# A change to a kernel

A Trainium2 kernel in Tile. Each change is traced through the code before it is run; then its result is given, and at the end why.

## The inputs

From the reference program:

~~~python
D_MODEL = 1024
BATCH = 1
SEQ = 2048
DEPTH = 1
GLA_HEADS = 4
GLA_DK = 64
GLA_DV = 128
GLA_KEY_W = GLA_HEADS * GLA_DK
GLA_VAL_W = GLA_HEADS * GLA_DV
GLA_GATE_RANK = 16
GLA_GATE_NORMALIZER = 16.0
GLA_CHUNK = 64
POOL_GROUPS = 4
POOL_WINDOWS = (2, 4, 8, 16)
POOL_W = D_MODEL // 2
POOL_GW = POOL_W // POOL_GROUPS
IN_WIDTHS = (GLA_KEY_W, GLA_KEY_W, GLA_VAL_W, GLA_VAL_W, GLA_GATE_RANK, POOL_W, D_MODEL, D_MODEL)
D_IN = sum(IN_WIDTHS)
N_GROUPS = 4
EXPERTS_PER_GROUP = 8
N_EXPERTS = N_GROUPS * EXPERTS_PER_GROUP
TOP_K_IN_GROUP = 2
D_EXPERT = 256
MOE_BLOCK = 128
NORM_EPS = 1e-6
kernel_name = "hybrid_gla_pool_hmoe_block"
_drawn_inputs = setup_inputs
def setup_inputs(seed: int = 0) -> dict:
    key = jax.random.key(seed)
    ks = jax.random.split(key, 24)
    L, D = DEPTH, D_MODEL
    nrm = lambda k, shape, s: jax.random.normal(k, shape, jnp.float32) * s
    return {
        "x": nrm(ks[0], (BATCH, SEQ, D), 1.0),
        "norm1_g": 1.0 + nrm(ks[1], (L, D), 0.05),
        "w_in": nrm(ks[2], (L, D, D_IN), D ** -0.5),
        "w_alpha_up": nrm(ks[3], (L, GLA_GATE_RANK, GLA_KEY_W), GLA_GATE_RANK ** -0.5),
        "b_alpha": nrm(ks[4], (L, GLA_KEY_W), 0.1),
        "gla_norm_g": 1.0 + nrm(ks[5], (L, GLA_VAL_W), 0.05),
        "w_gla_branch": nrm(ks[6], (L, GLA_VAL_W, D), GLA_VAL_W ** -0.5),
        "pool_w": nrm(ks[7], (L, POOL_GROUPS, POOL_GW, POOL_GW), POOL_GW ** -0.5),
        "pool_scale": 1.0 + nrm(ks[8], (L, POOL_W), 0.05),
        "w_pool_branch": nrm(ks[9], (L, POOL_W, D), POOL_W ** -0.5),
        "w_out": nrm(ks[10], (L, D, D), D ** -0.5),
        "norm2_g": 1.0 + nrm(ks[11], (L, D), 0.05),
        "w_router_group": nrm(ks[12], (L, D, N_GROUPS), D ** -0.5),
        "b_router_group": nrm(ks[13], (L, N_GROUPS), 0.01),
        "w_router_expert": nrm(ks[14], (L, N_GROUPS, D, EXPERTS_PER_GROUP), D ** -0.5),
        "b_router_expert": nrm(ks[15], (L, N_GROUPS, EXPERTS_PER_GROUP), 0.01),
        "w_exp_gate": nrm(ks[16], (L, N_EXPERTS, D, D_EXPERT), D ** -0.5),
        "w_exp_up": nrm(ks[17], (L, N_EXPERTS, D, D_EXPERT), D ** -0.5),
        "w_exp_down": nrm(ks[18], (L, N_EXPERTS, D_EXPERT, D), D_EXPERT ** -0.5),
        "norm_f_g": 1.0 + nrm(ks[19], (D,), 0.05),
    }
def setup_inputs(seed=0):
    import zlib
    import numpy as np
    out = dict(_drawn_inputs(seed))
    spreads = {}
    factors = {'b_router_group': 6.509, 'b_router_expert': 4.598}
    for name, (base, spread) in spreads.items():
        noise = np.random.default_rng([zlib.crc32(name.encode()), seed]).standard_normal(out[name].shape)
        drawn = base * np.exp(spread * noise) if base else spread * noise
        out[name] = __import__('jax').numpy.asarray(drawn.astype(out[name].dtype))
    for name, factor in factors.items():
        out[name] = (out[name] * factor).astype(out[name].dtype)
    return out
~~~

## The kernel

This version passes the check below. Parts that the changes do not touch are left out, as marked.

~~~python
from contextlib import ExitStack
import numpy as np
import concourse.bass as bass
from concourse import mybir
F32 = mybir.dt.float32
F16 = mybir.dt.float16
BF16 = mybir.dt.bfloat16
I32 = mybir.dt.int32
AF = mybir.ActivationFunctionType
OP = mybir.AluOpType
AX = mybir.AxisListType
PSUM = bass.MemoryType.PSUM
D = 1024
KT = 8
TB = 512
TT = TB // 128
NE = 32
RW = 56
CAP = 128 + RW
PW = 1024
EPS = 1e-6
WSC = 64.0
ASC = 16.0
# ... lines 24 to 40 stand in the diff
        self.pp = e(tc.tile_pool(name="pp", bufs=1, space=PSUM))
        self.mix = ExitStack()
        m = self.mix.enter_context
        self.early = ExitStack()
        self.ce = self.early.enter_context(tc.tile_pool(name="ce", bufs=1))
# ... lines 46 to 54 stand in the diff
        return self.pp.tile([128, 512], F32, name="acc", bufs=4)
    def aux(self):
        return self.pp.tile([128, 512], F32, name="aux", bufs=4)
    def auxh(self):
        return self.pp.tile([128, 1024], F16, name="auxh", tag="aux", bufs=4)
    def consts(self):
        nc, cp, A = self.nc, self.cp, self.A
        V, S, P = nc.vector, nc.scalar, nc.gpsimd
        self.g1 = self.ce.tile([128, D], F32, name="g1r")
        nc.sync.dma_start(self.g1, A["g1r"].to_broadcast([128, D]))
        V.tensor_scalar(self.g1, self.g1, ASC, None, op0=OP.mult)
        self.mhalf = cp.tile([128, 16], F32, name="mhalf")
# ... lines 67 to 69 left out
        self.ident = cp.tile([128, 128], F32, name="ident")
        V.tensor_scalar(self.ident, dif, 0.0, None, op0=OP.is_equal)
        self.identh = cp.tile([128, 128], F16, name="identh")
        V.tensor_copy(self.identh, self.ident)
    def consts2(self):
        nc, cp, A = self.nc, self.cp, self.A
        V, S, P = nc.vector, nc.scalar, nc.gpsimd
        dif = self.dif
        self.cst = cp.tile([128, 10], F32, name="cst")
        nc.sync.dma_start(self.cst, A["cst"])
        self.caus = self.ce.tile([128, 128], I32, name="caus")
        V.tensor_scalar(self.caus, dif, 0.0, None, op0=OP.is_ge)
        self.tri = self.cx.tile([128, 128], BF16, name="tri")
        V.tensor_scalar(self.tri, dif, 0.0, None, op0=OP.is_gt)
        self.onesb = cp.tile([128, 128], BF16, name="onesb")
        V.memset(self.onesb, 1.0)
        self.rmask = self.ce.tile([128, TB], BF16, name="rmask")
# ... lines 87 to 97 stand in the diff
        t1 = cp.tile([128, 16], F32, name="t1")
        P.iota(t1, pattern=[[1, 16]], base=1, channel_multiplier=0, allow_small_or_imprecise_dtypes=True)
        self.ratio = cp.tile([128, 4, 16], F32, name="ratio")
# ... lines 101 to 106 left out
        self.wau = self.ce.tile([128, 256], F32, name="wau")
        nc.sync.dma_start(self.wau, A["wau"])
        self.wa = self.small_split("wa", A["wa"], 256)
        self.pw = self.small_split("pw", A["pw"], 512)
        self.wr = self.small_split("wr", A["wr"], 288)
        self.brow = self.cx.tile([128, 36], F32, name="brow")
        nc.sync.dma_start(self.brow, A["brow"].to_broadcast([128, 36]))
        self.St = [[self.ce.tile([128, 256], F32, name=f"S{p}{i}") for i in range(2)] for p in range(2)]
# ... lines 115 to 117 left out
        self.sT = [self.ce.tile([128, 512], F32, name=f"sT{i}") for i in range(2)]
        for i in range(2):
            P.memset(self.sT[i], 0.0)
        self.halo = cp.tile([128, 4, 16], F32, name="halo")
        V.memset(self.halo, 0.0)
        self.nsc = 0
        self.route_consts()
# ... lines 125 to 173 stand in the diff
        if dma:
            for i in range(2):
                getattr(nc, self.TQ).dma_start(dst(i), hh[i], transpose=True)
            return
        for i in range(2):
            pt = self.auxh()
            for k in range(KT):
                nc.tensor.transpose(pt[:, k * 128:(k + 1) * 128], hh[i][:, k * 128:(k + 1) * 128], self.identh)
            p3 = pt.rearrange("p (k t) -> p k t", k=KT)
            if i == 0:
                nc.scalar.activation(dst(i), p3, AF.Copy)
            else:
                nc.vector.tensor_copy(dst(i), p3)
    def x_load(self, b, t):
# ... lines 188 to 201 stand in the diff
        rhs = rhs or self.hT
        n = len(rhs)
        for k in range(n):
            for i, (a, c) in enumerate(self.PASSES):
                nc.tensor.matmul(ps, w(a, k), rhs[k][:, c], start=k == 0 and i == 0, stop=k == n - 1 and i == 2)
    def chunk(self, i):
        w = self.wsplit(self.A["wm"][i])
        return lambda a, k: w[:, a, k * 128:(k + 1) * 128]
    def p1a(self):
        nc = self.nc
        hT = self.hTn
        pa = self.aux()
        seq = [(k, a, c) for k in range(KT) for a, c in self.PASSES]
        for n, (k, a, c) in enumerate(seq):
            j = n % 4
            nc.tensor.matmul(pa[32 * j:32 * j + 32, :], self.wa[a][:, k * 32:(k + 1) * 32], hT[k][:, c],
                             start=n < 4, stop=n >= len(seq) - 4, tile_position=(0, 32 * j))
        asb = self.tmp()
# ... lines 220 to 226 stand in the diff
        for p in range(2):
            z = self.aux()
            nc.tensor.matmul(z, self.wau[:, p * 128:(p + 1) * 128], asb, start=True, stop=True)
            zs.append(z)
        for p in range(2):
            z = zs[p]
            ba = self.ba[:, p:p + 1]
            e = self.tmp()
            nc.scalar.activation(e, z, AF.Abs, bias=ba)
            nc.scalar.activation(e, e, AF.Exp, scale=-1.0)
            nc.scalar.activation(e, e, AF.Ln, bias=1.0)
            la = self.tmp()
            nc.vector.tensor_scalar(la, z, ba, 0.0, op0=OP.add, op1=OP.min)
            nc.vector.tensor_tensor(la, la, e, op=OP.subtract)
# ... lines 241 to 247 stand in the diff
            s = 1.0 / 16.0
            nc.scalar.activation(E[0], d, AF.Exp, scale=s)
            nc.scalar.activation(E[1], d, AF.Exp, scale=-s)
            nc.scalar.activation(E[2], B, AF.Exp, scale=s)
            d = self.tmp()
            d3 = d.rearrange("p (s t) -> p s t", s=TT)
            nc.vector.tensor_tensor(d3, B3, B3[:, :, 127:128].to_broadcast([128, TT, 128]), op=OP.subtract)
            nc.scalar.activation(E[3], d, AF.Exp, scale=-s)
            dec = self.xe.tile([128, TT, 1], F32, name="dec", bufs=4)
            nc.vector.tensor_copy(dec, E[2].rearrange("p (s t) -> p s t", s=TT)[:, :, 127:128])
            self.E.append(E)
            self.dec.append(dec)
    def p2q(self, p):
        nc = self.nc
        E = self.E[p]
        ps = self.acc()
        self.proj(self.chunk(Q0 + p), ps)
        qs = DSC * 0.125
        nc.vector.scalar_tensor_tensor(E[0], ps, qs, E[0], op0=OP.mult, op1=OP.mult)
        nc.vector.scalar_tensor_tensor(E[2], ps, qs, E[2], op0=OP.mult, op1=OP.mult)
    def p2k(self, p):
        nc = self.nc
        E = self.E[p]
        ps = self.acc()
        self.proj(self.chunk(K0 + p), ps)
        nc.vector.scalar_tensor_tensor(E[3], ps, DSC, E[3], op0=OP.mult, op1=OP.mult)
        nc.vector.scalar_tensor_tensor(E[1], ps, DSC, E[1], op0=OP.mult, op1=OP.mult)
    def p2t(self, p):
        nc = self.nc
# ... lines 277 to 283 stand in the diff
        nc = self.nc
        for k in range(KT):
            for i, (a, c) in enumerate(self.PASSES):
                nc.tensor.matmul(ps, lhs[k][:, c, t * 128:(t + 1) * 128], w[k // 2][:, a, (k % 2) * 512:(k % 2 + 1) * 512],
                                 start=k == 0 and i == 0, stop=k == KT - 1 and i == 2)
# ... lines 289 to 305 stand in the diff
        par = self.nsc % 2
        S0 = [self.St[p][par] for p in range(2)]
        S1 = [self.St[p][1 - par] for p in range(2)]
# ... lines 309 to 311 left out
        pq = [self.aux(), self.aux()]
        for p in range(2):
            for h in range(2):
                r = slice(h * 64, (h + 1) * 64)
                nc.tensor.matmul(pq[h][:, p * 128:(p + 1) * 128], self.E[p][1][r, c], self.E[p][0][r, c], start=True,
# ... lines 317 to 327 left out
        for p in range(2):
            for h in range(2):
                r = slice(h * 64, (h + 1) * 64)
                q = slice(h * 128, (h + 1) * 128)
                nc.vector.scalar_tensor_tensor(S1[p][r, q], S0[p][r, q], self.dec[p][r, s, :],
                                               pi[r, p * 128:(p + 1) * 128], op0=OP.mult, op1=OP.add)
        return S0, sT
    def gla_b(self, s, S0, sT):
        nc = self.nc
        c = slice(s * 128, (s + 1) * 128)
        v = self.v[s]
        po = self.aux()
        for p in range(2):
            nc.tensor.matmul(po[:, p * 256:(p + 1) * 256], self.E[p][2][:, c], S0[p], start=True, stop=False)
# ... lines 342 to 365 stand in the diff
        w = 2 << g
# ... lines 367 to 373 stand in the diff
        if b == 0:
# ... lines 375 to 429 stand in the diff
        nc = self.nc
        if t == 0:
            self.L = self.x2.tile([128, TT, 36], F32, name="L", bufs=1)
        pl = self.aux()
        for k in range(KT):
            for i, (a, c) in enumerate(self.PASSES):
                nc.tensor.matmul(pl[:, :36], h2[a][:, k], self.wr[c][:, k * 36:(k + 1) * 36],
                                 start=k == 0 and i == 0, stop=k == KT - 1 and i == 2)
        nc.vector.scalar_tensor_tensor(self.L[:, t], pl[:, :36], DSC, self.brow, op0=OP.mult, op1=OP.add)
# ... lines 439 to 490 stand in the diff
        def logits(t):
            self.logits(t, h2[t])
        def mm(t, hf):
# ... lines 494 to 500 stand in the diff
            s, n = self.weights(0), self.weights(1)
            for i in (0, 1, 3, 4):
                self.split1(s, i)
# ... lines 504 to 522 stand in the diff
            logits(3)
            self.route(b, 2, 1)
            self.route(b, 3, 1)
            self.mid.close()
            self.mq = self.ctx.enter_context(self.tc.tile_pool(name="mq", bufs=1))
            self.gf = self.mq.tile([128, D], F32, name="gfr")
            self.nc.sync.dma_start(self.gf, self.A["gfr"].to_broadcast([128, D]))
            for i in (2, 5):
# ... lines 531 to 552 stand in the diff
    def route_consts(self):
        nc, cp = self.nc, self.cp
        V, P = nc.vector, nc.gpsimd
        self.c32 = cp.tile([128, 32], F32, name="c32")
        P.iota(self.c32, pattern=[[-1, 32]], base=32, channel_multiplier=0, allow_small_or_imprecise_dtypes=True)
        self.i32 = cp.tile([128, 32], F32, name="i32")
        P.iota(self.i32, pattern=[[1, 32]], base=0, channel_multiplier=0, allow_small_or_imprecise_dtypes=True)
        self.tok1 = cp.tile([128, self.NTT], F32, name="tok1")
        P.iota(self.tok1, pattern=[[128, self.NTT]], base=1, channel_multiplier=1, allow_small_or_imprecise_dtypes=True)
        self.slot = cp.tile([128, 256], F32, name="slot")
# ... lines 563 to 585 left out
    def rt(self, shape, dt=F32):
# ... lines 587 to 593 left out
        nc.vector.tensor_reduce(m, x, axis=AX.X, op=OP.max)
        k = self.rt(shape)
        nc.vector.tensor_tensor(k, x, m.to_broadcast(shape), op=OP.is_equal)
        nc.vector.tensor_tensor(k, k, cnt[:, None, :].to_broadcast(shape), op=OP.mult)
        m2 = self.rt(shape[:2] + [1])
        nc.vector.tensor_reduce(m2, k, axis=AX.X, op=OP.max)
        oh = self.rt(shape)
        nc.vector.tensor_tensor(oh, k, m2.to_broadcast(shape), op=OP.is_equal)
        return oh, m
    def route(self, b, t0=0, TT=TT):
        nc = self.nc
        V, S = nc.vector, nc.scalar
        L = self.L[:, t0:t0 + TT]
# ... lines 607 to 618 left out
        V.tensor_tensor(ohb, oh1, oh2, op=OP.add)
# ... lines 620 to 635 left out
        V.tensor_tensor(d, gl, gm.to_broadcast([128, TT, 4]), op=OP.subtract)
        e, f = self.rt([128, TT, 4]), self.rt([128, TT, 4])
        S.activation(e, d, AF.Sigmoid)
        S.activation(f, d, AF.Sigmoid, scale=-1.0)
        V.reciprocal(f, f)
        V.tensor_tensor(e, e, f, op=OP.mult)
        pg = self.rt([128, TT, 1])
        V.tensor_reduce(pg, e, axis=AX.X, op=OP.add)
        V.reciprocal(pg, pg)
        dl = self.rt([128, TT, 1])
        V.tensor_tensor(dl, m1, m2, op=OP.subtract)
        w2 = self.rt([128, TT, 2])
        S.activation(w2[:, :, 0:1], dl, AF.Sigmoid)
        self.end = [S.activation(w2[:, :, 1:2], dl, AF.Sigmoid, scale=-1.0).ins]
        V.tensor_tensor(fld[:, :, :, 1], w2, pg.to_broadcast([128, TT, 2]), op=OP.mult)
        sg = self.rt([128, TT, 1])
        V.tensor_tensor(sg, ex[:, :, 0:1], ex[:, :, 1:2], op=OP.is_lt)
        V.tensor_scalar(sg, sg, 2.0, -1.0, op0=OP.mult, op1=OP.add)
        V.tensor_tensor(fld[:, :, 0, 0:1], self.tok1[:, tb, None], sg, op=OP.mult)
        V.tensor_scalar(fld[:, :, 1, 0:1], fld[:, :, 0, 0:1], -1.0, None, op0=OP.mult)
        for i, oh in enumerate((oh1, oh2)):
            q = self.rt([128, TT, 32])
            V.tensor_tensor(q, oh, pr3, op=OP.mult)
# ... lines 659 to 665 stand in the diff
                Ak = self.x2.tile([128, 256], F32, name="Ak", bufs=2)
                V.tensor_scalar(Ak, self.slot, rk[:, t, i:i + 1], None, op0=OP.is_equal)
                st, sp = t == 0 and i == 0, t == TT - 1 and i == 1
                nc.tensor.matmul(pm[:, :64], Ak[:, :128], Bk[:, t].rearrange("p f e -> p (f e)"), start=st, stop=sp)
                for h in range(2):
                    rhs = Bk[:, t].rearrange("p f (c h e) -> p (f c) h e", h=2, e=8)[:, :, h]
                    nc.tensor.matmul(pe[h][:64, :32], Ak[:, 128 + 64 * h:192 + 64 * h], rhs, start=st, stop=sp)
        for T, p in ((self.Tm, pm[:, :64]), (self.Tr[0], pe[0][:64, :32]), (self.Tr[1], pe[1][:64, :32])):
            T2 = T.rearrange("p f e -> p (f e)")
            V.tensor_tensor(T2, T2, p, op=OP.add)
    def tables(self):
        mp, V = self.mp, self.nc.vector
# ... lines 678 to 690 left out
        V.tensor_scalar(t, self.tab[1][3], 2.0, None, op0=OP.mult)
# ... lines 692 to 694 left out
    def spill(self):
        nc, mp = self.nc, self.mp
        V = nc.vector
        T = lambda name, sh=[32], dt=F32: mp.tile([128] + sh, dt, name="s" + name)
        pc = self.aux()
# ... lines 700 to 714 left out
        V.tensor_tensor_scan(self.ct, one, self.nt, 0.0, op0=OP.mult, op1=OP.add)
# ... lines 716 to 723 left out
        for _, _, l, _ in self.tab:
# ... lines 725 to 727 left out
        V = self.nc.vector
# ... lines 729 to 743 left out
    def moe(self):
        tc = self.tc
        self.mp = self.ctx.enter_context(tc.tile_pool(name="mp", bufs=1))
# ... lines 747 to 761 left out
        E = mybir.EngineType
# ... lines 763 to 774 left out
    DM, TQ = (False, True, True, 2), "sync"
# ... lines 776 to 781 left out
    def load(self, src, down):
        f = self.mq.tile([128, PW], F32, name="msd", bufs=self.BSD) if down else self.mw.tile([128, PW], F32, name="mst", bufs=self.BST)
        self.nc.sync.dma_start(f, src)
        return f
# ... lines 786 to 794 left out
    def split(self, s):
        for i in self.ORDER:
            self.split1(s, i)
# ... lines 798 to 807 left out
    def rows(self, s, i):
        P = s["P"]
        ii, w, l, _ = self.tab[i == 2]
        c = P // 2 + P % 2 * 8 if i == 2 else s["e"][i]
        dst, ix = (self.out.rearrange("n (h c) -> (n h) c", h=2), self.half) if i == 2 else (self.out, ii)
# ... lines 813 to 821 left out
    def mo_x(self, s, i):
        nc, mp, P, H = self.nc, self.mp, s["P"], s["H"][i]
# ... lines 824 to 826 left out
        if i < 2:
            for a in range(2):
                pt = self.auxh()
# ... lines 830 to 851 left out
    def base(self, s, i):
        P = s["P"]
# ... lines 854 to 874 left out
        for o, ps in ((0, pg), (1, pu)):
# ... lines 876 to 882 left out
    def mo_act(self, s, h):
        nc, mp = self.nc, self.mp
        pg, pu = s["ps"][h]
        sg = mp.tile([128, 2 * CAP], F32, name="sg", bufs=2)
        nc.scalar.activation(sg, pg, AF.Sigmoid, scale=DSC)
        nc.vector.scalar_tensor_tensor(sg, pg, DSC, sg, op0=OP.mult, op1=OP.mult)
# ... lines 889 to 900 left out
    def mo_out(self, s, i, x, w):
        nc = self.nc
        for hf in range(2):
# ... lines 904 to 908 left out
            xh = x[:, hf * 512:(hf + 1) * 512]
# ... lines 910 to 912 left out
        ps = self.acc()
# ... lines 914 to 920 left out
        nc.vector.scalar_tensor_tensor(x, ps, w, x, op0=OP.mult, op1=OP.add)
    def finish(self, s, i):
        nc = self.nc
        x, o, _, l, nl = s["X"][i]
# ... lines 925 to 934 left out
        P = s["P"]
# ... lines 936 to 953 left out
    def overflow(self):
        nc, tc = self.nc, self.tc
        V = nc.vector
# ... lines 957 to 960 left out
        with tc.For_i(0, n):
# ... lines 962 to 985 left out
            pt = self.aux()
# ... lines 987 to 992 left out
            ii, w, _, _ = self.columns(tb, "o", mp)
# ... lines 994 to 1003 left out
            for a in range(2):
                pt = self.auxh()
# ... lines 1006 to 1014 left out
            V.tensor_scalar(self.it, self.it, 1.0, None, op0=OP.add)
        n = nc.values_load(self.tot[0:1, 1:2], min_val=0, max_val=nt, skip_runtime_bounds_check_because="0 or all tiles")
        with tc.For_i(0, n) as t:
            x = self.mxs[0]
            rows = self.out[bass.ds(t * 128, 128)]
            nc.sync.dma_start(x, rows)
            y, r = self.rstd(x)
            V.scalar_tensor_tensor(y, x, r, self.gf, op0=OP.mult, op1=OP.mult)
            nc.sync.dma_start(rows, y)
def hybrid(tc, A, out, NTOK=2048, cap=CAP, dbg=None):
    nc = tc.nc
# ... lines 1026 to 1036 stand in the diff
        tail = []
        for b in range(m.NB):
            tail = m.block(b, tail)
        m.mix.close()
        m.moe()
def layout(i):
    f = lambda a: np.asarray(a)
    w_in = f(i["w_in"])[0]
    def chan(w):
# ... lines 1046 to 1055 stand in the diff
    up = np.concatenate([up, np.zeros_like(up)] * 4, axis=0)
    col = lambda x: x.reshape(-1, 128).T
    wr = np.concatenate([f(i["w_router_group"])[0], f(i["w_router_expert"])[0].transpose(1, 0, 2).reshape(D, 32)], axis=1)
    we = np.concatenate([f(i["w_exp_gate"])[0].reshape(NE, 8, 128, 256).transpose(0, 2, 1, 3).reshape(NE, 128, 2048),
                         f(i["w_exp_up"])[0].reshape(NE, 8, 128, 256).transpose(0, 2, 1, 3).reshape(NE, 128, 2048),
                         f(i["w_exp_down"])[0].reshape(NE, 2, 128, 1024).transpose(0, 2, 1, 3).reshape(NE, 128, 2048)],
# ... lines 1062 to 1069 stand in the diff
        "wr": wr.reshape(8, 128, 36).transpose(1, 0, 2).reshape(128, 288),
        "brow": np.concatenate([f(i["b_router_group"])[0].ravel(), f(i["b_router_expert"])[0].ravel()])[None],
        "cst": np.concatenate([col(f(i["gla_norm_g"])[0]), col(f(i["pool_scale"])[0]),
                               col(f(i["b_alpha"])[0])], axis=1),
# ... lines 1074 to 1078 left out
    return {k: np.ascontiguousarray(v) for k, v in A.items()}
# ... lines 1080 to 1091 left out
~~~

## The check

Each version is built for the chip and then run in the instruction-level simulator with its race detector on. The run must end, and the outputs must be finite and agree with the reference within bounds. A version can fail by a data race, a semaphore race, a deadlock, NaN or inf, wrong values, a read of memory that it has not written, or a refusal by the build. The simulator fills memory that was never written with NaN and refuses most reads of bytes that still belong to an earlier tile. Tile gives a tile its slot at its first write; tiles of one tag take their slots in the order in which the code first writes them, while other ready work may be reordered; a deadlock over slots is found when the kernel is built. The race detector takes semaphore waits and drains, with what follows from them, as order. Queue order serves between TensorE's matmuls and transposes, except in the row-tile case below; on another engine it does not order a compute instruction's write after an earlier compute instruction's read, whatever the distance. It also counts as data races, when nothing orders them, two engines on one PSUM bank and 32-partition quadrant, reads included; two matmuls from different row tiles of one tiling mode into one bank and quadrant; and two Pool instructions in which different Q7 cores both read or both write the same 16 partitions, the cores being counted from each operand's start partition. A wait on an engine's compute instruction covers its earlier compute instructions. Most reads of SBUF or PSUM bytes last written under another tensor's name are refused, padding included.

## Change 1, to the kernel above

~~~diff
--- before.py
+++ after.py
@@ -24,17 +24,18 @@
 DSC = 1.0 / (WSC * ASC)
 BIG = 1.0e30
 OOB = 16384.0
-Q0, K0, U0, GG0, GP0, BR0, NCH = 0, 2, 4, 8, 16, 24, 32
-V0, R0, O0, NMV = 0, 4, 8, 16
+Q0, K0, U0 = 0, 2, 4
+V0, R0, GG0, GP0, O0, BG0, BP0 = 0, 4, 8, 16, 24, 32, 36
 class Mixer:
     def __init__(self, ctx, tc, A, NTOK, cap, out):
         self.ctx, self.tc, self.nc, self.A = ctx, tc, tc.nc, A
         self.NTOK, self.NB, self.cap, self.out = NTOK, NTOK // TB, cap, out
         self.NTT = NTOK // 128
         self.pools()
-        self.xl = [self.x_load(0, 0)]
+        self.xl = {0: self.x_load(0, 0)}
         self.consts()
-        self.xl += [self.x_load(0, t) for t in range(1, TT)]
+        for t in (2, 1, 3):
+            self.xl[t] = self.x_load(0, t)
     def pools(self):
         tc, e = self.tc, self.ctx.enter_context
         self.cp = e(tc.tile_pool(name="cp", bufs=1))
@@ -46,9 +47,7 @@
         self.xe = self.early.enter_context(tc.tile_pool(name="xe", bufs=1))
         self.cx = m(tc.tile_pool(name="cx", bufs=1, side="right"))
         self.x2 = m(tc.tile_pool(name="x2", bufs=1, side="right"))
-        self.xp = m(tc.tile_pool(name="xp", bufs=1, side="right"))
         self.mid = ExitStack()
-        self.vr = self.mid.enter_context(tc.tile_pool(name="vr", bufs=1, side="right"))
         self.wp = self.mid.enter_context(tc.tile_pool(name="wp", bufs=1, side="right"))
         self.H = tc.dram_tile([self.NTOK, 2, D], F16, name="h2d")
     def acc(self):
@@ -87,11 +86,12 @@
         V.memset(self.rmask, 1.0)
         for s in range(TT):
             V.memset(self.rmask[:, s * 128:s * 128 + 1], 0.0)
-        self.gg = cp.tile([128, 4], F32, name="gg")
-        V.tensor_scalar(self.gg, self.cst[:, 0:4], ASC, None, op0=OP.mult)
         self.ps = cp.tile([128, 4], F32, name="ps")
         V.tensor_scalar(self.ps, self.cst[:, 4:8], DSC * ASC, None, op0=OP.mult)
         self.ba = self.cst[:, 8:10]
+        self.ggr = self.ce.tile([128, 512], F32, name="ggr")
+        nc.sync.dma_start(self.ggr, A["ggr"].to_broadcast([128, 512]))
+        V.tensor_scalar(self.ggr, self.ggr, ASC, None, op0=OP.mult)
         self.g2 = self.cx.tile([128, D], F32, name="g2r")
         nc.sync.dma_start(self.g2, A["g2r"].to_broadcast([128, D]))
         V.tensor_scalar(self.g2, self.g2, ASC, None, op0=OP.mult)
@@ -125,49 +125,53 @@
     def small_split(self, name, src, n):
         nc = self.nc
         cx = self.cx if name == "wr" else self.ce
-        f = self.wp.tile([128, 1024], F32, name="wst", bufs=3)
+        f = self.wp.tile([128, 1024], F32, name="wst", bufs=self.NST)
         nc.sync.dma_start(f[:, :n], src)
         h = cx.tile([128, n], F16, name=name + "h")
         l = cx.tile([128, n], F16, name=name + "l")
         nc.scalar.activation(h, f[:, :n], AF.Copy, scale=WSC)
         nc.vector.scalar_tensor_tensor(l, f[:, :n], WSC, h, op0=OP.mult, op1=OP.subtract)
         return h, l
+    def stage(self, src):
+        f = self.wp.tile([128, 1024], F32, name="wst", bufs=self.NST)
+        self.nc.sync.dma_start(f, src)
+        return f
     def wsplit(self, src):
-        nc = self.nc
-        f = self.wp.tile([128, 1024], F32, name="wst", bufs=3)
-        nc.sync.dma_start(f, src)
-        w = self.wp.tile([128, 2, 1024], F16, name="wh", bufs=9)
+        return self.halves(self.stage(src))
+    def halves(self, f):
+        nc = self.nc
+        w = self.wp.tile([128, 2, 1024], F16, name="wh", bufs=self.NWH)
         nc.scalar.activation(w[:, 0], f, AF.Copy, scale=WSC)
         nc.vector.scalar_tensor_tensor(w[:, 1], f, WSC, w[:, 0], op0=OP.mult, op1=OP.subtract)
         return w
-    def tmp(self):
-        return self.x2.tile([128, TB], F32, name="tmp", bufs=5)
+    def et(self, shape=(128, TB), dt=F32):
+        return self.xe.tile(list(shape), dt, name="et", bufs=self.NET)
+    def bt(self, shape=(128, TB), dt=F32):
+        return self.x2.tile(list(shape), dt, name="bt", bufs=self.NBT)
+    tmp = bt
+    NST, NWH, NET, NBT = 6, 7, 18, 16
     def rms(self, ss, n, cnt):
         nc = self.nc
         r = self.x2.tile([128, 16], F32, name="rms", bufs=6)
         nc.vector.tensor_scalar(r[:, :n], ss, 1.0 / cnt, EPS, op0=OP.mult, op1=OP.add)
         nc.gpsimd.tensor_tensor(r[:, :n], r[:, :n], self.mhalf[:, :n], op=OP.pow)
         return r
-    def transposed_pair(self, dst, src_tiles, cols, gain):
-        nc = self.nc
-        pt = self.aux()
-        for i, x in enumerate(src_tiles):
-            nc.tensor.transpose(pt[:, i * 128:(i + 1) * 128], x[:, cols], self.ident)
-        nc.scalar.activation(dst[:, 0], pt, AF.Copy, scale=gain)
-        nc.vector.scalar_tensor_tensor(dst[:, 1], pt, gain, dst[:, 0], op0=OP.mult, op1=OP.subtract)
     def normed(self, x, g, store=None, quick=False):
         nc = self.nc
-        j = self.x2.tile([128, D], F16, name="junk", tag="tmp", bufs=5)
+        j = self.bt([128, D], F16)
         s = self.x2.tile([128, 1], F32, name="nss", bufs=4)
         nc.scalar.activation(j, x, AF.Square, accum_out=s)
         r = self.rms(s, 1, D)
         nc.vector.scalar_tensor_tensor(x, x, r[:, 0:1], g, op0=OP.mult, op1=OP.mult)
-        hh = [self.x2.tile([128, D], F16, name="hh", bufs=5) for _ in range(2)]
-        nc.scalar.activation(hh[0], x, AF.Copy)
-        (nc.vector if quick else nc.gpsimd).tensor_tensor(hh[1], x, hh[0], op=OP.subtract)
+        hh = self.hilo(x, nc.vector if quick else nc.gpsimd)
         if store is not None:
             for i in range(2):
                 nc.gpsimd.dma_start(store[:, i, :], hh[i])
+        return hh
+    def hilo(self, x, eng):
+        hh = [self.bt([128, D], F16) for _ in range(2)]
+        self.nc.scalar.activation(hh[0], x, AF.Copy)
+        eng.tensor_tensor(hh[1], x, hh[0], op=OP.subtract)
         return hh
     def turn(self, hh, dst, dma):
         nc = self.nc
@@ -188,14 +192,96 @@
         x = self.x2.tile([128, D], F32, name="x", bufs=4)
         self.nc.sync.dma_start(x, self.A["x"][b * TB + t * 128:b * TB + (t + 1) * 128, :])
         return x
-    def p0_norm(self, b, t):
-        return self.normed(self.xl[t] if b == 0 else self.x_load(b, t), self.g1)
-    def p0_turn(self, t, hh, dma=True):
-        if t == 0:
+    def p0_norm(self, b, i, eng=None):
+        xs = [self.xl[t] if b == 0 else self.x_load(b, t) for t in (i, i + 2)]
+        hh = [self.normed(x, self.g1) for x in xs]
+        x0, x2 = xs
+        n = D // 2
+        e = self.nc.gpsimd if eng is None else eng
+        e.tensor_tensor(x2[:, n:], x2[:, :n], x2[:, n:], op=OP.add)
+        e.tensor_tensor(x2[:, :n], x0[:, :n], x2[:, :n], op=OP.subtract)
+        e.tensor_tensor(x0[:, :n], x2[:, n:], x0[:, :n], op=OP.subtract)
+        e.tensor_tensor(x0[:, n:], x0[:, n:], x0[:, :n], op=OP.subtract)
+        return hh + [self.hilo(x, self.nc.vector) for x in xs]
+    def p0_turn(self, i, hh, dma=True):
+        if i == 0:
             H = self.xe.tile([128, 2, KT, TB], F16, name="hT", bufs=1)
-            self.hTn, self.Hn = [H[:, :, k, :] for k in range(KT)], H
-        H = self.Hn
-        self.turn(hh, lambda i: H[:, i, :, t * 128:(t + 1) * 128], dma)
+            HS = self.xe.tile([128, 2, 2, 2, KT, 128], F16, name="hS", bufs=1)
+            self.hTn, self.Hn, self.HSn = [H[:, :, k, :] for k in range(KT)], H, HS
+        H, HS = self.Hn, self.HSn
+        for j, t in enumerate((i, i + 2)):
+            self.turn(hh[j], lambda a: H[:, a, :, t * 128:(t + 1) * 128], dma)
+        for j in range(2):
+            self.turn(hh[2 + j], lambda a: HS[:, i, j, a], True)
+    def sevens(self, H, HS):
+        raw = lambda t2, k2: lambda i, a, k: H[:, a, k2 * 4 + k, (2 * t2 + i) * 128:(2 * t2 + i + 1) * 128]
+        sm = lambda j, k2: lambda i, a, k: HS[:, i, j, a, k2 * 4 + k]
+        return {"A11": raw(0, 0), "A12": raw(0, 1), "A22": raw(1, 1), "S2": sm(0, 0), "S4": sm(0, 1), "S3": sm(1, 0), "S1": sm(1, 1)}
+    def seven(self, L, n1, n2, new, post, fill=()):
+        nc = self.nc
+        I = range(2)
+        fill = list(fill)
+        def product(name, w):
+            if fill:
+                fill.pop(0)()
+            ps = []
+            for i in I:
+                p = self.acc() if i else self.aux()
+                for k in range(4):
+                    for m, (a, c) in enumerate(self.PASSES):
+                        nc.tensor.matmul(p, L[name](i, c, k), w[k // 2][:, a, (k % 2) * 512:(k % 2 + 1) * 512],
+                                         start=k == 0 and m == 0, stop=k == 3 and m == 2)
+                ps.append(p)
+            return ps
+        def load(n, k2):
+            return [self.stage(self.A["wv"][n + 2 * k2 + j]) for j in I]
+        def split(f):
+            return [self.halves(x) for x in f]
+        def less(out, x, y):
+            for o, p, q in zip(out, x, y):
+                self.LE(nc).tensor_tensor(o, p, q, op=OP.subtract)
+        def add(o, ps, x):
+            for i in I:
+                nc.vector.scalar_tensor_tensor(o[i], ps[i], DSC, x[i], op0=OP.mult, op1=OP.add)
+        c11, c12, c21, c22 = ([None] * 2 for _ in range(4))
+        b11 = load(n1, 0)
+        p = product("A11", split(b11))
+        for i in I:
+            c11[i] = new()
+            nc.scalar.activation(c11[i], p[i], AF.Copy, scale=DSC)
+        b12 = load(n2, 0)
+        less(b11, b12, b11)
+        p = product("S1", split(b11))
+        for i in I:
+            c12[i] = new()
+        add(c12, p, c11)
+        b22 = load(n2, 1)
+        less(b12, b22, b12)
+        p = product("S3", split(b12))
+        for i in I:
+            c22[i], c21[i] = new(), new()
+        add(c22, p, c12)
+        add(c21, p, c11)
+        p = product("S4", split(b22))
+        add(c12, p, c12)
+        less(b22, b22, b11)
+        p = product("S2", split(b22))
+        for c in (c12, c22, c21):
+            add(c, p, c)
+        for i in I:
+            post(i, 1, c12[i])
+            post(i + 2, 1, c22[i])
+        b21 = load(n1, 1)
+        p = product("A12", split(b21))
+        add(c11, p, c11)
+        for i in I:
+            post(i, 0, c11[i])
+        less(b21, b21, b22)
+        p = product("A22", split(b21))
+        add(c21, p, c21)
+        for i in I:
+            post(i + 2, 0, c21[i])
+    LE = staticmethod(lambda nc: nc.gpsimd)
     PASSES = ((0, 0), (0, 1), (1, 0))
     def proj(self, w, ps, rhs=None):
         nc = self.nc
@@ -220,7 +306,7 @@
         nc.scalar.activation(asb, pa, AF.Copy, scale=DSC)
         self.asb = asb
     def p1b(self):
-        nc, xp = self.nc, self.xp
+        nc = self.nc
         asb = self.asb
         self.E, self.dec = [], []
         zs = []
@@ -241,7 +327,7 @@
             B = self.tmp()
             nc.vector.tensor_tensor_scan(B, self.rmask, la, 0.0, op0=OP.mult, op1=OP.add)
             B3 = B.rearrange("p (s t) -> p s t", s=TT)
-            E = [self.xe.tile([128, TB], F32, name="E", bufs=8) for _ in range(4)]
+            E = [self.et() for _ in range(4)]
             d = self.tmp()
             d3 = d.rearrange("p (s t) -> p s t", s=TT)
             nc.vector.tensor_tensor(d3, B3, B3[:, :, 63:64].to_broadcast([128, TT, 128]), op=OP.subtract)
@@ -277,7 +363,7 @@
         pt = self.aux()
         for s in range(TT):
             nc.tensor.transpose(pt[:, s * 128:(s + 1) * 128], self.E[p][3][:, s * 128:(s + 1) * 128], self.ident)
-        ke = self.xe.tile([128, TB], F32, name="kend", bufs=2)
+        ke = self.et()
         nc.scalar.activation(ke, pt, AF.Copy)
         self.kend[p] = ke
     def tokmajor(self, lhs, w, t, ps):
@@ -289,17 +375,25 @@
     def p3v(self, t, w):
         ps = self.acc()
         self.tokmajor(self.hT, w, t, ps)
-        v = self.vr.tile([128, 512], F32, name="v", tag="vr", bufs=8)
+        v = self.v[t] = self.et()
         self.nc.scalar.activation(v, ps, AF.Copy, scale=DSC)
-        self.v.append(v)
     def p3r(self, t, w):
-        nc = self.nc
         ps = self.acc()
         self.tokmajor(self.hT, w, t, ps)
-        r = self.vr.tile([128, 512], F32, name="r", tag="vr", bufs=8)
-        nc.scalar.activation(r, ps, AF.Sigmoid, scale=DSC)
-        nc.vector.scalar_tensor_tensor(r, ps, DSC, r, op0=OP.mult, op1=OP.mult)
-        self.rs.append(r)
+        r = self.rs[t] = self.et()
+        self.nc.scalar.activation(r, ps, AF.Sigmoid, scale=DSC)
+        self.nc.vector.scalar_tensor_tensor(r, ps, DSC, r, op0=OP.mult, op1=OP.mult)
+    def p3(self, fill):
+        nc = self.nc
+        def post(t, n, x):
+            if n == 0:
+                self.v[t] = x
+                return
+            g = self.tmp()
+            nc.scalar.activation(g, x, AF.Sigmoid)
+            nc.gpsimd.tensor_tensor(x, x, g, op=OP.mult)
+            self.rs[t] = x
+        self.seven(self.L7, V0, R0, self.et, post, fill)
     def gla_a(self, s):
         nc = self.nc
         c = slice(s * 128, (s + 1) * 128)
@@ -342,24 +436,30 @@
             for h in (2 * p, 2 * p + 1):
                 nc.tensor.matmul(po[:, h * 128:(h + 1) * 128], sT[:, h * 128:(h + 1) * 128],
                                  v[:, h * 128:(h + 1) * 128], start=False, stop=h % 2 == 1)
-        j = self.x2.tile([128, 512], F16, name="junk2", tag="tmp", bufs=5)
+        j = self.tmp([128, 512], F16)
         ss = self.xe.tile([128, 4], F32, name="oss", bufs=3)
         for h in range(4):
             nc.scalar.activation(j[:, h * 128:(h + 1) * 128], po[:, h * 128:(h + 1) * 128], AF.Square,
                                  accum_out=ss[:, h:h + 1])
-        nc.vector.tensor_tensor(self.rs[s], self.rs[s], po, op=OP.mult)
+        o = self.rs[s]
+        nc.vector.tensor_tensor(o, o, po, op=OP.mult)
         r = self.rms(ss, 4, 128)
-        o3 = self.rs[s].rearrange("p (h c) -> p h c", h=4)
-        nc.vector.tensor_tensor(o3, o3, r[:, :4, None].to_broadcast([128, 4, 128]), op=OP.mult)
-    def gla_t(self, h):
-        o = self.xp.tile([128, 2, TB], F16, name="om", bufs=8)
-        self.transposed_pair(o, self.rs, slice(h * 128, (h + 1) * 128), self.gg[:, h:h + 1])
-        self.oT.append(o)
+        for h in range(4):
+            n = slice(h * 128, (h + 1) * 128)
+            nc.vector.scalar_tensor_tensor(o[:, n], o[:, n], r[:, h:h + 1], self.ggr[:, n], op0=OP.mult, op1=OP.mult)
+        self.oT.append(self.turned(o))
+    def turned(self, x):
+        nc = self.nc
+        hl, o = self.bt([128, 2, 512], F16), self.bt([128, 8, 128], F16)
+        nc.scalar.activation(hl[:, 0], x, AF.Copy)
+        nc.gpsimd.tensor_tensor(hl[:, 1], x, hl[:, 0], op=OP.subtract)
+        getattr(nc, self.TQ).dma_start(o, hl.rearrange("p a c -> p (a c)"), transpose=True)
+        return o
     def pool_u(self, b, g):
-        nc, xp = self.nc, self.xp
+        nc = self.nc
         ps = self.acc()
         self.proj(self.chunk(U0 + g), ps)
-        u = self.xe.tile([128, 16 + TB], F32, name="u", bufs=2)
+        u = self.et([128, 16 + TB])
         nc.vector.tensor_copy(u[:, 0:16], self.halo[:, g])
         nc.scalar.activation(u[:, 16:], ps, AF.Copy, scale=DSC)
         nc.vector.tensor_copy(self.halo[:, g], u[:, TB:])
@@ -367,7 +467,7 @@
         a, sh, lo = u, 1, 17 - w
         while sh < w:
             lo += sh
-            n = self.xe.tile([128, 16 + TB], F32, name="us", bufs=2)
+            n = self.et([128, 16 + TB])
             nc.gpsimd.tensor_tensor(n[:, lo:], a[:, lo:], a[:, lo - sh:16 + TB - sh], op=OP.add)
             a, sh = n, sh * 2
         assert lo == 16
@@ -375,55 +475,59 @@
             nc.vector.tensor_tensor(a[:, 16:32], a[:, 16:32], self.ratio[:, g], op=OP.mult)
         pd = self.tmp()
         nc.vector.scalar_tensor_tensor(pd, a[:, 16:], 1.0 / w, u[:, 16:], op0=OP.mult, op1=OP.subtract)
-        pc = self.x2.tile([128, 2, TB], F16, name="pc", bufs=1)
+        pc = self.bt([128, 2, TB], F16)
         nc.scalar.activation(pc[:, 0], pd, AF.Copy, scale=ASC)
         nc.vector.scalar_tensor_tensor(pc[:, 1], pd, ASC, pc[:, 0], op0=OP.mult, op1=OP.subtract)
         return pc
     def pool_w(self, g, pc):
-        nc, xp = self.nc, self.xp
+        nc = self.nc
         ps = self.aux()
         self.proj(lambda a, k: self.pw[a][:, g * 128:(g + 1) * 128], ps, [pc])
-        m = xp.tile([128, 2, TB], F16, name="om", bufs=8)
+        m = self.bt([128, 2, TB], F16)
         sc = self.ps[:, g:g + 1]
         nc.scalar.activation(m[:, 0], ps, AF.Copy, scale=sc)
         nc.vector.scalar_tensor_tensor(m[:, 1], ps, sc, m[:, 0], op0=OP.mult, op1=OP.subtract)
         self.mixT.append(m)
-    def gate(self, j):
-        nc, xp = self.nc, self.xp
-        s1, s2 = self.tmp(), self.tmp()
-        for s, c0 in ((s2, GP0), (s1, GG0)):
-            ps = self.acc()
-            self.proj(self.chunk(c0 + j), ps)
-            nc.scalar.activation(s, ps, AF.Sigmoid, scale=DSC)
-        return s1, s2
-    def gate_y(self, j, s1, s2):
-        nc, xp = self.nc, self.xp
-        w = self.chunk(BR0 + j)
-        yp = self.acc()
-        self.proj(lambda a, k: w(a, k + 4), yp, self.mixT)
-        nc.vector.scalar_tensor_tensor(s2, yp, DSC * ASC, s2, op0=OP.mult, op1=OP.mult)
-        yg = self.acc()
-        self.proj(w, yg, self.oT)
-        nc.vector.scalar_tensor_tensor(s1, yg, DSC * ASC, s1, op0=OP.mult, op1=OP.mult)
-        nc.gpsimd.tensor_tensor(s1, s1, s2, op=OP.add)
-        m = self.vr.tile([128, 2, TB], F16, name="mT", tag="vr", bufs=KT)
-        nc.scalar.activation(m[:, 0], s1, AF.Copy)
-        nc.gpsimd.tensor_tensor(m[:, 1], s1, m[:, 0], op=OP.subtract)
-        self.mT.append(m)
+    def gates(self, c):
+        s = {}
+        def post(t, n, x):
+            self.nc.scalar.activation(x, x, AF.Sigmoid)
+            s[t, n] = x
+        self.seven(self.L7, GG0 + 4 * c, GP0 + 4 * c, self.et, post)
+        return s
+    def merge(self, c, s):
+        nc = self.nc
+        for n, w0 in ((1, BP0), (0, BG0)):
+            w = [self.wsplit(self.A["wv"][w0 + 2 * c + j]) for j in range(2)]
+            for t in range(TT):
+                ps = self.acc()
+                for k in range(4):
+                    for i, (a, b) in enumerate(self.PASSES):
+                        lhs = self.oT[t][:, 4 * b + k] if n == 0 else self.mixT[k][:, b, t * 128:(t + 1) * 128]
+                        nc.tensor.matmul(ps, lhs, w[k // 2][:, a, (k % 2) * 512:(k % 2 + 1) * 512],
+                                         start=k == 0 and i == 0, stop=k == 3 and i == 2)
+                x = s[t, n]
+                nc.vector.scalar_tensor_tensor(x, ps, DSC * ASC, x, op0=OP.mult, op1=OP.mult)
+                if n == 0:
+                    nc.gpsimd.tensor_tensor(x, x, s[t, 1], op=OP.add)
+                    self.mT[t].append(self.turned(x))
     def out_mm(self, b, t, hf, w):
         nc = self.nc
         if hf == 0:
-            self.xo = self.x_load(b, t)
+            self.xo[t] = self.x_load(b, t)
         ps = self.acc()
-        self.tokmajor(self.mT, w[hf], t, ps)
-        xh = self.xo[:, hf * 512:(hf + 1) * 512]
+        for k in range(KT):
+            for i, (a, c) in enumerate(self.PASSES):
+                nc.tensor.matmul(ps, self.mT[t][k // 4][:, 4 * c + k % 4], w[k // 2][:, a, (k % 2) * 512:(k % 2 + 1) * 512],
+                                 start=k == 0 and i == 0, stop=k == KT - 1 and i == 2)
+        xh = self.xo[t][:, hf * 512:(hf + 1) * 512]
         nc.vector.scalar_tensor_tensor(xh, ps, DSC, xh, op0=OP.mult, op1=OP.add)
     def out_norm(self, b, t, quick=False):
         rows = slice(b * TB + t * 128, b * TB + (t + 1) * 128)
-        self.nc.gpsimd.dma_start(self.out[rows, :], self.xo)
-        return self.normed(self.xo, self.g2, self.H[rows], quick)
+        self.nc.gpsimd.dma_start(self.out[rows, :], self.xo[t])
+        return self.normed(self.xo[t], self.g2, self.H[rows], quick)
     def out_turn(self, hh, dma):
-        h2 = [self.xp.tile([128, KT, 128], F16, name="h2T", tag="om", bufs=8) for _ in range(2)]
+        h2 = [self.bt([128, KT, 128], F16) for _ in range(2)]
         self.turn(hh, lambda i: h2[i], dma)
         return h2
     def logits(self, t, h2):
@@ -439,52 +543,43 @@
     def block(self, b, tail):
         last = b + 1 == self.NB
         tail = tail + [lambda: None] * (4 - len(tail))
-        self.hT = self.hTn
+        self.hT, self.L7 = self.hTn, self.sevens(self.Hn, self.HSn)
         self.kend = [None, None]
-        self.rs, self.oT, self.mixT, self.mT = [], [], [], []
+        self.oT, self.mixT, self.mT, self.xo = [], [], [[] for _ in range(TT)], {}
         if b:
-            self.v = []
+            self.v, self.rs = {}, {}
+            self.p3([lambda: None] + tail)
         self.p2q(0)
-        tail[0]()
         self.p2k(0)
-        tail[1]()
         self.p2q(1)
         self.p2t(0)
-        tail[2]()
         self.p2k(1)
-        tail[3]()
-        if b:
-            wv = [self.wsplit(self.A["wv"][V0 + j]) for j in range(4)]
-            self.p3v(0, wv)
+        if b == 0:
+            wr = [self.wsplit(self.A["wv"][R0 + j]) for j in range(4)]
+            self.p3r(0, wr)
             self.p2t(1)
             for t in range(1, TT):
-                self.p3v(t, wv)
-        wr = [self.wsplit(self.A["wv"][R0 + j]) for j in range(4)]
-        if b == 0:
-            self.p3r(0, wr)
+                self.p3r(t, wr)
+        else:
             self.p2t(1)
+        pc = None
         for t in range(TT):
             g = self.gla_a(t)
-            if t or b:
-                self.p3r(t, wr)
+            pn = self.pool_u(b, t)
+            if t:
+                self.pool_w(t - 1, pc)
+            pc = pn
             self.gla_b(t, *g)
-        pc = self.pool_u(b, 0)
-        for g in range(1, 4):
-            pn = self.pool_u(b, g)
-            self.pool_w(g - 1, pc)
-            self.gla_t(g - 1)
-            pc = pn
-        self.gla_t(3)
+        sg = self.gates(0)
+        self.pool_w(3, pc)
+        self.merge(0, sg)
+        sg = self.gates(1)
+        self.merge(1, sg)
         nx = {}
-        for j in range(KT):
-            if j == KT - 2 and not last:
-                for t in range(2):
-                    nx[t] = self.p0_norm(b + 1, t)
-            sg = self.gate(j)
-            if j == 0:
-                self.pool_w(3, pc)
-            self.gate_y(j, *sg)
-        wo = [[self.wsplit(self.A["wv"][O0 + 4 * hf + j]) for j in range(4)] for hf in range(2)]
+        if not last:
+            for i in range(2):
+                nx[i] = self.p0_norm(b + 1, i)
+                self.p0_turn(i, nx[i], self.DM[1])
         hh, h2 = {}, {}
         def turn(t):
             h2[t] = self.out_turn(hh[t], self.DM[2] and not (last and t >= self.DM[3]))
@@ -494,7 +589,9 @@
             self.out_mm(b, t, hf, wo)
             if hf:
                 hh[t] = self.out_norm(b, t, last and t >= self.QT)
+        wo = [self.wsplit(self.A["wv"][O0 + j]) for j in range(4)]
         mm(0, 0)
+        mm(1, 0)
         if last:
             self.early.close()
             self.mw = self.ctx.enter_context(self.tc.tile_pool(name="mw", bufs=1))
@@ -504,19 +601,20 @@
             for i in (0, 1, 3, 4):
                 self.fetch(n, i)
             self.first = [s, n]
+        mm(2, 0)
+        mm(3, 0)
+        wo = [self.wsplit(self.A["wv"][O0 + 4 + j]) for j in range(4)]
+        if last:
             mm(0, 1)
-            mm(1, 0)
             mm(1, 1)
             turn(0)
-            mm(2, 0)
+            mm(2, 1)
             logits(0)
             self.route(b, 0, 1)
-            mm(2, 1)
             turn(1)
-            mm(3, 0)
+            mm(3, 1)
             logits(1)
             self.route(b, 1, 1)
-            mm(3, 1)
             turn(2)
             logits(2)
             turn(3)
@@ -531,22 +629,13 @@
                 self.fetch(s, i)
             return None
         mm(0, 1)
-        for t in range(2):
-            self.p0_turn(t, nx[t], self.DM[1])
-        for t in range(2, 4):
-            nx[t] = self.p0_norm(b + 1, t)
-        mm(1, 0)
         mm(1, 1)
-        for t in range(2, 4):
-            self.p0_turn(t, nx[t], self.DM[1])
         self.p1a()
         turn(0)
-        mm(2, 0)
         mm(2, 1)
         self.p1b()
         turn(1)
         logits(0)
-        mm(3, 0)
         mm(3, 1)
         logits(1)
         return [lambda: turn(2), lambda: (logits(2), turn(3)), lambda: logits(3), lambda: self.route(b)]
@@ -659,7 +748,7 @@
             V.tensor_reduce(rk[:, :, i:i + 1], q, axis=AX.X, op=OP.add)
         pm, pe = self.aux(), [self.aux(), self.aux()]
         for i, oh in enumerate((oh1, oh2)):
-            Bk = self.x2.tile([128, TT, 2, 32], F32, name="Bk", tag="tmp", bufs=5)
+            Bk = self.bt([128, TT, 2, 32])
             for f in range(2):
                 V.tensor_tensor(Bk[:, :, f], oh, fld[:, :, i, f:f + 1].to_broadcast([128, TT, 32]), op=OP.mult)
             for t in range(TT):
@@ -1026,11 +1115,12 @@
     with ExitStack() as ctx:
         m = Mixer(ctx, tc, A, NTOK, cap, out)
         wv = [m.wsplit(A["wv"][V0 + j]) for j in range(4)]
-        m.v = []
-        for t in range(TT):
-            m.p0_turn(t, m.p0_norm(0, t), m.DM[0])
+        m.v, m.rs = {}, {}
+        for i in range(2):
+            m.p0_turn(i, m.p0_norm(0, i, nc.vector), m.DM[0])
             m.hT = m.hTn
-            m.p3v(t, wv)
+            for t in (i, i + 2):
+                m.p3v(t, wv)
         m.consts2()
         m.p1a()
         m.p1b()
@@ -1046,10 +1136,11 @@
         k, n = w.shape[0] // 128, w.shape[1] // 128
         return np.ascontiguousarray(w.reshape(k, 128, n, 128).transpose(2, 1, 0, 3).reshape(n, 128, k * 128))
     def mov(w):
-        return w.reshape(4, 2, 128, 512).transpose(0, 2, 1, 3).reshape(4, 128, 1024)
+        return w.reshape(-1, 2, 128, 512).transpose(0, 2, 1, 3).reshape(-1, 128, 1024)
+    def cols(w):
+        return [mov(w[:, c:c + 512]) for c in range(0, w.shape[1], 512)]
     o = np.cumsum([0, 256, 256, 512, 512, 16, 512, 1024, 1024])
     q, k, v, r, a, u, gg, gp = (w_in[:, o[n]:o[n + 1]] for n in range(8))
-    br = np.concatenate([chan(f(i["w_gla_branch"])[0]), chan(f(i["w_pool_branch"])[0])], axis=2)
     wo = f(i["w_out"])[0]
     wa = np.concatenate([a, np.zeros_like(a)], axis=1)
     up = f(i["w_alpha_up"])[0]
@@ -1062,8 +1153,10 @@
                         axis=2)
     A = {
         "x": f(i["x"])[0],
-        "wm": np.concatenate([chan(q), chan(k), chan(u), chan(gg), chan(gp), br]),
-        "wv": np.concatenate([mov(v), mov(r), mov(wo[:, :512]), mov(wo[:, 512:])]),
+        "wm": np.concatenate([chan(q), chan(k), chan(u)]),
+        "wv": np.concatenate(cols(v) + cols(r) + cols(gg) + cols(gp) + cols(wo) + cols(f(i["w_gla_branch"])[0])
+                             + cols(f(i["w_pool_branch"])[0])),
+        "ggr": f(i["gla_norm_g"])[0][None],
         "wa": wa.reshape(8, 128, 32).transpose(1, 0, 2).reshape(128, 256),
         "wau": up,
         "pw": f(i["pool_w"])[0].transpose(1, 0, 2).reshape(128, 512),
~~~

### Trace

1. The diff in order.
 - Chunk constants are renumbered; `xl` becomes a dict and x tiles load in order 0, 2, 1, 3.
 - Pools `xp` and `vr` go. Tag `wst` gets 6 slots, `wh` 7, the new `et` 18 (pool xe) and `bt` 16 (pool x2); `tmp` becomes `bt`.
 - `gg` becomes the row tile `ggr` in `ce`.
 - `p0_norm` forms four sums of a token-tile pair; `p0_turn` fills `hT` and a new `hS`.
 - `seven` does a 2x2 block product in seven products, used for V/R and the gates.
 - `gla_t` and `transposed_pair` give way to `turned`, a DMA transpose; `gates`, `merge` and `out_mm` are token-major.
 - `block`, `Bk`, the prologue in `hybrid` and `layout` follow.

2. Are the block sums right? Take x0 as A11|A12 and x2 as A21|A22, n = 512. The four operations give x2[n:] = A21+A22 = S1, x2[:n] = A11-A21 = S3, x0[:n] = S1-A11 = S2, x0[n:] = A12-S2 = S4. `HS[:, i, j, a]` has j=0 for x0 and j=1 for x2, so `"S2": sm(0, 0), "S4": sm(0, 1), "S3": sm(1, 0), "S1": sm(1, 1)` names them correctly. The raw halves were already copied by `hilo` inside `normed` before x is overwritten; Tile tracks that write after read.

3. Is `seven` correct algebra? c11 = A11·B11 = P1. `less(b11, b12, b11)` gives T1 = B12-B11; S1·T1 = P5, c12 = P1+P5. b12 becomes T3 = B22-B12; S3·T3 = P7, c22 = P1+P5+P7, c21 = P1+P7. S4·B22 = P3 goes to c12. b22 becomes T2 = B22-T1; P6 goes to c12, c22, c21. A12·B21 completes c11. `less(b21, b21, b22)` is B21-T2, so A22 times it is subtracted T4's product, as C21 needs. All four blocks match. `post` on c12 and c22 comes after their last add, so the in-place sigmoid spoils nothing.

4. Weight indices. `cols` gives v 0-3, r 4-7, gg 8-15, gp 16-23, wo 24-31, the GLA branch (512 rows, two pieces for each of two column blocks) 32-35, the pool branch 36-39. These equal V0, R0, GG0, GP0, O0, BG0, BP0. `n + 2 * k2 + j` and `w0 + 2 * c + j` stay inside them.

5. `turned`: hl flattened is 512 high then 512 low columns, so o[:, 0:4] is high and 4:8 low; `4 * b + k` and `4 * c + k % 4` select by the pass's activation index. Source and destination are 2-byte SBUF, 128 partitions. The issuing queue is `TQ` = "sync", as in `turn`. The Trainium skill (DMA page) says transposes from different descriptor streams corrupt each other; here all printed ones are on one stream.

6. Scales: `ggr` carries ASC, `pool_w` makes ASC-scaled halves, `merge` multiplies by DSC*ASC, `out_mm` by DSC. Each product contains WSC*ASC, so mT carries ASC and the output carries 1. Sums of a few normed values at scale 16 and weights at 64 stay far below the fp16 limit, and three passes keep the same low-part precision.

7. Could `et` deadlock on 18 slots? For b ≥ 1, E has 8 and `p3` makes 8, so 16. `p2t(0)` adds one (17) and frees E[0][3]; `p2t(1)` repeats, ending at 16. At t=0 `pool_u` has w=2, one trip, u and one n: 18, exactly full. `gla_b(0)` then frees v[0] and rs[0]: 14. At t=1 (w=4) u, n1, n2 make 17. At t=3 u plus two make 13. Gates need 8 after all of this ends. It fits.

8. Could `bt` deadlock on 16? At merge(0), n=0, t=3: the remaining oT matters little, an upper count is oT 4 + mixT 4 + mT 3 + hl and o = 13. In merge(1) the n=1 pass comes first, so mixT is free before mT grows: at t=3, 7+2. Then `p0_norm(b+1, 0)`: mT 8, each `normed` leaves 2 with its j freed, each `hilo` 2, reaching 8+8 = 16, exactly full. `p0_turn(0)` stands before `p0_norm(b+1, 1)`, so those eight are read out first. Near the end, `p1b` holds 8 older tiles plus at most about four of its own. No point exceeds 16 on the printed lines.

9. Staging: `wst` holds b11, b12, b22 as pairs = 6; b12 ends at S3 and b11 at T2, before b21 loads. `wh` needs 2 per product; the first `wo` (4) ends with `mm(3, 0)`, before the second `wo` is made. `x` needs 4, and the p0 tiles end before `out_mm` loads. `hT` and `hS` have one slot each, and gates(1) reads them last before `p0_turn` creates the next.

10. PSUM: each product takes one aux and one acc bank and its results are consumed before the next product runs a fill. The fill `route` needs three aux. `fill` has five entries against seven products, so all tails run. The matmuls of `product`, `merge` and `out_mm` write full separate banks. GpSimd reads only SBUF in `less`, `post`, `hilo` and `merge`.

11. Last block: `early.close()` frees ce and xe after `mm(1, 0)`. Later lines use mT, oT-free `bt`, `wr`, `brow`, `g2`, all on the right side. None printed reads E, `ggr` or `hS` there. The tile `n` in `pool_u` is written from lo and next read from lo of the same level, so no unwritten column is read.

12. Space in bytes: xe 38016 + 16384 + 16384 + 224 = 71008; ce 19968; cx 5664; wp 13 × 4096 = 53248; x2 without `rt` 52288; about 4400 visible in cp: about 206576 of about 208 KiB. What `rt` and other omitted lines take cannot be formed, so a refusal for space stays open but is not shown. At the opening of `mw` the right side has shrunk (old tmp, hh, pc, xp, vr and wp 104448, now bt and wp 86016).

13. Weighing: the algebra, indices and lifetimes close. The riskiest new access is the exactly full `bt` in `p0_norm` of the next block; `self.p0_turn(i, nx[i], self.DM[1])` inside the same loop closes it. Unseen `rt` space is the remaining doubt. The forecast is a pass.

Verdict before the run: it passes the check (chance of passing: 77 in 100).

### Result

The version passed the check.

## Why change 1 passed

A near version deadlocked:

~~~text
DeadlockException: Deadlock detected!
Tile x_2275 (needed by I-2276, InstDMACopy from kernel.py::193) is waiting for a slot of tag 'x' (without tag= or offset=, a tile's tag is its name) of pool 'x2' (bufs=4); all of that tag's slots are held by x_2143, x_2171, x_2199, x_2227.
Tile wh_2778 (needed by I-2779, InstActivation from kernel.py::144) is waiting for a slot of tag 'wh' (without tag= or offset=, a tile's tag is its name) of pool 'wp' (bufs=7); all of that tag's slots are held by wh_2625, wh_2628, wh_2667, wh_2670, wh_2713, wh_2716, wh_2775.
[cut]
~~~

From that version to this one (the hunks that bear on the fault; 3 others are left out):

~~~diff
--- before.py
+++ after.py
@@ -577,6 +578,7 @@
         nx = {}
         if not last:
-            nx[0] = self.p0_norm(b + 1, 0)
-            self.p0_turn(0, nx[0], self.DM[1])
+            for i in range(2):
+                nx[i] = self.p0_norm(b + 1, i)
+                self.p0_turn(i, nx[i], self.DM[1])
         hh, h2 = {}, {}
         def turn(t):
@@ -627,6 +629,4 @@
                 self.fetch(s, i)
             return None
-        nx[1] = self.p0_norm(b + 1, 1)
-        self.p0_turn(1, nx[1], self.DM[1])
         mm(0, 1)
         mm(1, 1)
~~~

The tightest place is tag `x`, with four slots. `out_mm` loads `self.xo[t]` at `hf == 0`, so after `mm(3, 0)` all four slots are held until each `out_norm` has run.

The near version called `self.p0_norm(b + 1, 1)` exactly there, before `mm(0, 1)`. The message fits by count. x_2143, x_2171, x_2199 and x_2227 lie 28 apart, which is one `mm(t, 0)`. Another 28 and the second `wo` (four splits of five ids) lead to x_2275, the first x of that `p0_norm`.

The likely circle: x_2275 needs an `xo` slot, which is freed only after `normed(self.xo[t], ...)`. The `bt` tiles of that call come after those of `p0_norm(b + 1, 1)` in code, and tiles of one tag are first written in code order. The waiting wh_2778 is likely a follow-on: held ids in pairs three apart fit the next block's products, which need the unfinished `hT` and `hS`.

This version runs `for i in range(2):` over `p0_norm` and `p0_turn` before any `mm`. Its four x tiles are released by printed lines that need no `xo`. The eight `bt` tiles of pair 0 are read out by `p0_turn(0, ...)` before pair 1 asks. The slot-order rule comes from the check's text.

On a chip. No chip run of this version is shown, and a pass in the simulator leaves that open.

The trace in hindsight. Step 9 decided it with "the p0 tiles end before `out_mm` loads", together with step 8's count of 8+8 = 16 `bt` tiles; both recount correctly. Step 13 names the loop line that differs from the near version, though it credits it with `bt` only and not with the four `x` slots.

Step 12 is false in "about 4400 visible in cp". The printed cp tiles come to 3104 bytes with each padded to a multiple of 32, so the visible total is 205280, not "about 206576". Its other sums recount.

The pass settles the open doubt of step 12: the space taken by `rt` and other left-out lines fits. That part rested on unseen code.

To carry over. When a prefetch for the next block shares a tag with tiles held across two passes, and these leave it too few slots, check that its tiles are not first written between the load and the last read of those tiles. Follow the other shared tags too, since their code order can close the circle.
